# A change to a kernel

A Trainium2 kernel in Tile. Each change is traced through the code before it is run; then its result is given, and at the end why.

## The inputs

From the reference program:

~~~python
D_MODEL = 1024
BATCH = 1
SEQ = 512
DEPTH = 2
GRID_W = 64
CTX_LEN = 256
QBLOCK = 128
ROPE_THETA = 10000.0
NORM_EPS = 1e-6
NEG_INF = -1e30
DIFF_HEADS = 4
DIFF_QK_DIM = 32
DIFF_V_DIM = 64
SWA_Q_HEADS = 4
SWA_KV_HEADS = 2
SWA_HEAD_DIM = 64
WINDOW = 128
MLA_HEADS = 4
MLA_Q_RANK = 192
MLA_KV_RANK = 128
MLA_NOPE_DIM = 64
MLA_ROPE_DIM = 32
MLA_V_DIM = 64
GQA_Q_HEADS = 4
GQA_KV_HEADS = 2
GQA_HEAD_DIM = 64
FFN_DIM = 2816
CONV_WIDTH = 3
N_MOD = 6
DIFF_COLS = 4 * DIFF_HEADS * DIFF_QK_DIM + DIFF_HEADS * DIFF_V_DIM
SWA_COLS = (SWA_Q_HEADS + 2 * SWA_KV_HEADS) * SWA_HEAD_DIM
MLA_COLS = MLA_Q_RANK + MLA_KV_RANK + MLA_ROPE_DIM
GQA_COLS = (GQA_Q_HEADS + 2 * GQA_KV_HEADS) * GQA_HEAD_DIM
IN_COLS = DIFF_COLS + SWA_COLS + MLA_COLS + GQA_COLS
MIX_WIDTH = (DIFF_HEADS * DIFF_V_DIM + SWA_Q_HEADS * SWA_HEAD_DIM
             + MLA_HEADS * MLA_V_DIM + GQA_Q_HEADS * GQA_HEAD_DIM)
kernel_name = "hybrid_head_group_diffusion_trunk"
def setup_inputs(seed: int = 0) -> dict:
    key = jax.random.key(seed)
    keys = iter(jax.random.split(key, 32))
    L, D = DEPTH, D_MODEL
    def normal(shape, scale):
        return jax.random.normal(next(keys), shape, jnp.float32) * scale
    def gain(shape):
        return 1.0 + normal(shape, 0.05)
    return {
        "x": normal((BATCH, SEQ, D), 1.0),
        "c": normal((BATCH, D), 1.0),
        "ctx": normal((BATCH, CTX_LEN, D), 1.0),
        "c_ctx": normal((D,), 1.0),
        "w_mod": normal((L, D, N_MOD * D), 0.5 * D ** -0.5),
        "b_mod": normal((L, N_MOD * D), 0.01),
        "g_mix_pre": gain((L, D)),
        "g_mix_post": gain((L, D)),
        "g_ffn_pre": gain((L, D)),
        "g_ffn_post": gain((L, D)),
        "w_in": normal((L, D, IN_COLS), D ** -0.5),
        "diff_lam_q1": normal((L, DIFF_QK_DIM), 0.1),
        "diff_lam_k1": normal((L, DIFF_QK_DIM), 0.1),
        "diff_lam_q2": normal((L, DIFF_QK_DIM), 0.1),
        "diff_lam_k2": normal((L, DIFF_QK_DIM), 0.1),
        "diff_g_sub": gain((L, DIFF_V_DIM)),
        "swa_sink": normal((L, SWA_Q_HEADS), 1.0),
        "mla_g_q": gain((L, MLA_Q_RANK)),
        "mla_g_kv": gain((L, MLA_KV_RANK)),
        "mla_w_uq": normal((L, MLA_Q_RANK, MLA_HEADS * (MLA_NOPE_DIM + MLA_ROPE_DIM)), MLA_Q_RANK ** -0.5),
        "mla_w_ukv": normal((L, MLA_KV_RANK, MLA_HEADS * (MLA_NOPE_DIM + MLA_V_DIM)), MLA_KV_RANK ** -0.5),
        "gqa_g_q": gain((L, GQA_HEAD_DIM)),
        "gqa_g_k": gain((L, GQA_HEAD_DIM)),
        "w_out": normal((L, MIX_WIDTH, D), MIX_WIDTH ** -0.5),
        "ffn_w_up": normal((L, D, 2 * FFN_DIM), D ** -0.5),
        "ffn_conv_w": normal((L, CONV_WIDTH, 2 * FFN_DIM), CONV_WIDTH ** -0.5),
        "ffn_conv_b": normal((L, 2 * FFN_DIM), 0.01),
        "ffn_w_down": normal((L, FFN_DIM, D), FFN_DIM ** -0.5),
    }
def setup_inputs(seed=0):
    import zlib
    import numpy as np
    out = dict(_drawn_inputs(seed))
    spreads = {}
    factors = {'g_mix_pre': 2.896,
     'g_ffn_post': 2.824,
     'diff_lam_k1': 3.392,
     'diff_lam_q2': 6.309,
     'diff_lam_k2': 8.0,
     'diff_g_sub': 13.042,
     'swa_sink': 64.0,
     'mla_g_q': 8.0,
     'mla_g_kv': 6.954,
     'gqa_g_q': 8.0,
     'gqa_g_k': 8.0,
     'ffn_conv_b': 8.0}
    for name, (base, spread) in spreads.items():
        noise = np.random.default_rng([zlib.crc32(name.encode()), seed]).standard_normal(out[name].shape)
        drawn = base * np.exp(spread * noise) if base else spread * noise
        out[name] = jnp.asarray(drawn.astype(out[name].dtype))
    for name, factor in factors.items():
        out[name] = (out[name] * factor).astype(out[name].dtype)
    return out
~~~

## The kernel

This version passes the check below. Parts that the changes do not touch are left out, as marked.

~~~python
import math
from contextlib import ExitStack
import numpy as np
import concourse.bacc as bacc
import concourse.bass as bass
import concourse.tile as tile
from concourse import mybir
from concourse.bass_utils import run_bass_kernel_spmd
F32 = mybir.dt.float32
F32R = mybir.dt.float32r
AF = mybir.ActivationFunctionType
ALU = mybir.AluOpType
AX = mybir.AxisListType
PSUM = bass.MemoryType.PSUM
DRAM = bass.MemoryType.DRAM
P = 128
D = 1024
KD = D // P
S = 512
C = 256
T = S + C
L = 2
FFN = 2816
NF = FFN // P
EPS = 1e-6
NEG = -1e30
def _rot_rows(nheads, dim, half):
    n = dim // 4
    return [(h, a, half, i) for h in range(nheads) for a in range(2) for i in range(n)]
def _rot_cols(base, heads, dim):
    n = dim // 4
    out = []
    for half in range(2):
        for h in heads:
            for a in range(2):
                for i in range(n):
                    out.append(base + h * dim + a * 2 * n + half * n + i)
    return out
# ... lines 39 to 58 left out
DQ0, DK0, DQ1, DK1, SQ0, SQ1, SK, GQ0, GQ1, GK, ML0, ML1, ML2 = range(13)
def _take(w, cols):
    cols = np.asarray(cols)
    out = np.zeros(w.shape[:-1] + (len(cols),), w.dtype)
    ok = cols >= 0
    out[..., ok] = w[..., cols[ok]]
    return out
def _ktiles(w):
    lead = w.shape[:-2]
    k = w.shape[-2] // P
    return np.moveaxis(w.reshape(lead + (k, P, w.shape[-1])), -3, -2)
def _col(v):
    lead = v.shape[:-1]
    return np.moveaxis(v.reshape(lead + (v.shape[-1] // P, P)), -1, 0).reshape(P, -1)
PC_LAYER = {}
_o = 0
for _n, _w in (("gmp", 8), ("gmo", 8), ("gfp", 8), ("gfo", 8), ("bm", 48), ("w0", 44), ("w1", 44), ("w2", 44),
               ("cb", 44), ("gsub", 1), ("gq", 1), ("gk", 1), ("mq", 2), ("mkv", 1), ("sink", 4)):
    PC_LAYER[_n] = (_o, _w)
    _o += _w
PC_N = _o
def _tables():
# ... lines 81 to 83 left out
    def make(dim):
        n = dim // 4
        inv = (np.float32(10000.0) ** (-np.arange(n, dtype=np.float32) / np.float32(n))).astype(np.float32)
        r = np.arange(64) % (2 * n)
        a, i = r // n, r % n
        ang = np.where(a[:, None] == 0, row[None], col[None]).astype(np.float32) * inv[i][:, None]
        c, s = np.cos(ang).astype(np.float32), np.sin(ang).astype(np.float32)
        return np.concatenate([c, c], 0), np.concatenate([s, -s], 0)
# ... lines 92 to 99 left out
    m[:, 4] = np.where(k <= q, 0.0, NEG)
    mask = np.ascontiguousarray(m[:, 1:6]).reshape(P, 5 * P)
    sel = np.zeros((P, 4), np.float32)
    r = np.arange(P)
    for h in range(2):
        sel[:, h] = (r % 64) // 32 == h
        sel[:, 2 + h] = r // 64 == h
    return rope, mask, sel
def host_arrays(inp):
    f = {k: np.asarray(v) for k, v in inp.items()}
    a = {}
    xt = np.concatenate([f["x"][0].T, f["ctx"][0].T], 1)
    a["xt"] = xt.reshape(KD, P, T).transpose(1, 0, 2)
    a["cv"] = np.broadcast_to(np.stack([f["c"][0], f["c_ctx"]])[None], (P, 2, D))
# ... lines 114 to 116 left out
    a["winv"] = np.stack([_ktiles(_take(wi, t)) for t in (vd, vs)], 1)
    a["xn"] = np.concatenate([f["x"][0], f["ctx"][0]], 0).reshape(T // P, P, D)
    a["ct"] = np.stack([f["c"][0], f["c_ctx"]], 1).reshape(KD, P, 2).transpose(1, 0, 2)
    wm = f["w_mod"][0][:, :2 * D].reshape(KD, P, 2, 4, 256).transpose(3, 1, 0, 2, 4)
# ... lines 121 to 123 left out
    qn = [h * 96 + d for h in range(4) for d in range(64)]
    uqc = _take(uq, qn + [c + 64 if True else 0 for c in _rot_cols_mla()])
    uqp = np.zeros((L, 256, 384), np.float32)
    uqp[:, :192] = uqc
# ... lines 128 to 134 left out
    def put(name, l, v):
        o, w = PC_LAYER[name]
        pc[l][:, o:o + w] = np.asarray(v).reshape(P, w)
    r = np.arange(P)
    d64 = (r % 32) // 16 * 32 + (r // 64) * 16 + (r % 16)
    for l in range(L):
# ... lines 141 to 155 left out
        put("mkv", l, f["mla_g_kv"][l])
        put("sink", l, np.broadcast_to(f["swa_sink"][l][None], (P, 4)))
    a["pc"] = pc
    lam = np.stack([f["diff_lam_q1"], f["diff_lam_k1"], f["diff_lam_q2"], f["diff_lam_k2"]], 1)
    a["lam"] = np.broadcast_to(lam[None], (P,) + lam.shape)
    a["rope"], a["mask"], a["sel"] = _tables()
    a["ident"] = np.eye(P, dtype=np.float32)
    return {k: np.ascontiguousarray(v) for k, v in a.items()}
def _rot_cols_mla():
    out = []
    for half in range(2):
        for h in range(4):
            for ax in range(2):
                for i in range(8):
                    out.append(h * 96 + ax * 16 + half * 8 + i)
    return out
I32 = mybir.dt.int32
PB, PP = (5, 5), (3, 3)
ORDER = ("DQ0 DK0 late +4 Vd DQ1 SK d0 mask DK1 +3 SQ0 d1 +1 GK Vs +6 GQ0 SQ1 d2 cs0 cs1 GQ1 cs2 cs3 d3 +4 mla cg0 cg1 "
         "cg2 +4 mla cg3 +2 mla cl0 cl1 cl2 cl3 s0 s1 ctx s2 s3 g0 g1 g2 g3 l0 l1 l2 l3 rest out",
         "DQ0 Vd DK0 DK1 GQ0 mask Vs DQ1 SQ1 d0 SK d1 d2 GK GQ1 SQ0 d3 s0 s1 s2 mla mla g0 g1 g2 s3 mla out g3 "
         "l0 l1 l2 l3")
class Hidden:
    def __init__(self, pool, x=True, c=True):
        if x:
            self.x = [pool.tile([P, KD, S], F32R, tag="hx", name="hx") for _ in range(2)]
        if c:
            self.c = [pool.tile([P, KD, C], F32R, tag="hc", name="hc") for _ in range(2)]
    def seg(self, part, k, o, n):
        return self.x[part][:, k, o:o + n] if o < S else self.c[part][:, k, o - S:o - S + n]
class Prog:
    def __init__(self, tc, I, out, dump=None):
        self.tc, self.nc, self.I, self.out = tc, tc.nc, I, out
        self.dump = dump or {}
        self.ps = {}
    def pcc(self, l, name, j=0, n=1):
        o, _ = PC_LAYER[name]
        return self.pc[l][:, o + j:o + j + n]
    def split(self, src, hi, lo, eng):
        self.nc.scalar.activation(out=hi, in_=src, func=AF.Copy)
        eng.tensor_tensor(out=lo, in0=src, in1=hi.bitcast(F32), op=ALU.subtract)
    def weights(self, src, cols, pool=None, tags=("wh", "wl"), bufs=2, eng=None, raw="wr"):
        nc = self.nc
        raw = (self.wp if raw == "wr" else pool).tile([P, 1024], F32, tag=raw, bufs=2, name="wr")
        self.gate = nc.sync.dma_start(out=raw[:, :cols], in_=src)
        hi = (pool or self.wp).tile([P, 1024], F32R, tag=tags[0], bufs=bufs, name="wh")
        lo = (pool or self.wp).tile([P, 1024], F32R, tag=tags[1], bufs=bufs, name="wl")
        self.split(raw[:, :cols], hi[:, :cols], lo[:, :cols], eng or nc.gpsimd)
        return hi, lo
    def mm3(self, ps, lh, ll, rh, rl, first, last):
        mm = self.nc.tensor.matmul
        mm(ps, lh, rh, start=first, stop=False)
        mm(ps, lh, rl, start=False, stop=False)
        mm(ps, ll, rh, start=False, stop=last)
    def bank(self, tag):
        p, n, tag = (self.ps[tag] + (tag,))[:3]
        return p.tile([P, 512], F32, tag=tag, bufs=n, name=tag)
    def psum(self, st, name, **tags):
        p = st.enter_context(self.tc.tile_pool(name=name, bufs=1, space=PSUM, reuse_waits="tile"))
        self.ps.update({k: (p, v) for k, v in tags.items()})
    def wide(self, name, tag="A"):
        p, n = self.ps[tag]
        return p.tile([P, 1024], F32, tag=tag, bufs=n, name=name)
    def rsqrt(self, ss, n, inv):
        nc = self.nc
        v, y, w = (self.sp.tile([P, 12], F32, tag=t, bufs=2, name=t)[:, :n] for t in ("rs_v", "rs_y", "rs_w"))
# ... lines 222 to 233 left out
    def bcast(self, cols, nt, tag):
        ps = self.bank(tag)
        for t in range(nt):
            self.nc.tensor.matmul(ps[:, t * P:(t + 1) * P], cols(t), self.ident, start=True, stop=True)
        return ps
    def run(self):
        tc, nc, I = self.tc, self.nc, self.I
        with ExitStack() as st:
            cp = st.enter_context(tc.tile_pool(name="const", bufs=1))
# ... lines 243 to 246 left out
            self.wp = st.enter_context(tc.tile_pool(name="wp", bufs=2))
            self.hp = st.enter_context(tc.tile_pool(name="hp", bufs=2))
            self.sp = st.enter_context(tc.tile_pool(name="small", bufs=2))
            self.dp = st.enter_context(tc.tile_pool(name="dram", bufs=1, space=DRAM))
            self.xs = self.dp.tile([T // P, P, D], F32, name="xs")
            self.ys = [self.dp.tile([KD, P, T], F32, name=f"ys{l}") for l in range(L)]
            self.fc = self.dp.tile([C // P, P, D], F32, name="fc")
# ... lines 254 to 256 left out
    def layer(self, l, h):
# ... lines 258 to 260 left out
        with ExitStack() as st:
            with tc.tile_pool(name=f"mixa{l}", bufs=1, reuse_waits="tile") as ma:
                with ExitStack() as s2:
                    sp = s2.enter_context(ExitStack())
                    self.psum(sp, f"psM{l}", A=2, pj=1, po=1, tp=2)
                    if l == 0:
                        with tc.tile_pool(name="pre", bufs=1, reuse_waits="tile") as fp:
                            h = self.start(ma, fp)
                    self.mb = s2.enter_context(tc.tile_pool(name=f"mixb{l}", bufs=1, reuse_waits="tile"))
                    sq = s2.enter_context(ExitStack())
                    self.mq = sq.enter_context(tc.tile_pool(name=f"mixp{l}", bufs=1, reuse_waits="tile"))
                    self.mix(l, h, S if l else T, ma, sp, sq)
                self.psum(st, f"psD{l}", dn=2)
                with ExitStack() as s2:
                    self.psum(s2, f"psT{l}", tr=4)
                    h, up = self.wout(l, tiles, ma, s2.enter_context(tc.tile_pool(name=f"wo{l}", bufs=1, reuse_waits="tile")))
            with tc.tile_pool(name=f"ffn{l}", bufs=1, reuse_waits="tile") as fp:
                return self.ffn_main(l, tiles, fp, h, up)
    def start(self, ma, fp):
        nc, I, cp = self.nc, self.I, self.cp
        self.mods = [cp.tile([P, 6, KD, 2], F32, name=f"mods{l}") for l in range(L)]
        self.pc = [cp.tile([P, PC_N], F32, name=f"pc{l}") for l in range(L)]
        self.ident = cp.tile([P, P], F32, name="ident")
        self.onesp = cp.tile([P, P], F32, name="ones")
        self.ones = self.onesp[:, 0:1]
        nc.vector.memset(self.onesp, 1.0)
        ct = cp.tile([P, KD, 2], F32, name="ct")
# ... lines 288 to 290 left out
        def load(c):
            for k in (0, 4):
                w = fp.tile([P, 4, 512], F32, tag="wm0", bufs=4, name="wm0")
                self.gate = nc.sync.dma_start(out=w, in_=I["wm0"][c, :, k:k + 4])
                wm[c, k] = w
# ... lines 296 to 305 left out
        sc = self.sp.tile([P, KD, 2], F32, tag="sc0", bufs=1, name="sc0")
        sqs = [ma.tile([P, 6, 512], F32, tag="v", bufs=2, name="sqs") for _ in range(2)]
# ... lines 308 to 321 left out
        def shift(k, o, n):
            v = 0 if o < S else 1
            m = xt[k][:, o:o + n]
            b, a = self.mods[0][:, 0, k, v:v + 1], sc[:, k, v:v + 1]
            nc.scalar.activation(out=m, in_=m, func=AF.Identity, bias=b, scale=a)
            self.split(m, h.seg(0, k, o, n), h.seg(1, k, o, n), nc.gpsimd if v and k % 2 == 0 else nc.vector)
        ctr = fp.tile([P, KD, 4], F32R, name="ctr")
        self.split(ct, ctr[:, :, 0:2], ctr[:, :, 2:4], nc.vector)
        fold = fp.tile([4, 2], F32, name="fold")
# ... lines 331 to 333 left out
        for c in range(4):
# ... lines 335 to 355 left out
            row = fp.tile([4, 512], F32, tag="row", bufs=1, name="row")
# ... lines 357 to 378 left out
    def late(self):
        nc, I, cp = self.nc, self.I, self.cp
        self.identr = cp.tile([P, P], F32R, name="identr")
        nc.vector.tensor_copy(self.identr, self.ident)
        self.sel = cp.tile([P, 4], F32, name="sel")
        nc.sync.dma_start(out=self.sel, in_=I["sel"])
        for l in range(1, L):
            nc.sync.dma_start(out=self.pc[l], in_=I["pc"][l])
        self.lams()
    def dump_hl(self, name, h, n):
        o = self.dump[name]
        for k in range(KD):
            for x in range(2):
                for a, b in ((0, S), (S, C)):
                    self.nc.gpsimd.dma_start(out=o[x * D + k * P:x * D + (k + 1) * P, a:a + b], in_=h.seg(x, k, a, b).bitcast(F32))
    def lams(self):
        nc, cp = self.nc, self.cp
        lv = self.sp.tile([P, L, 4, 32], F32, tag="lamv", bufs=1, name="lamv")
        nc.sync.dma_start(out=lv, in_=self.I["lam"])
        self.lam, self.gsub = [], []
        for l in range(L):
            li = 0.8 - 0.6 * math.exp(-0.3 * l)
            pr = self.sp.tile([P, 2, 32], F32, tag="lpr", bufs=1, name="lpr")
            nc.vector.tensor_tensor(out=pr, in0=lv[:, l, 0:4:2, :], in1=lv[:, l, 1:4:2, :], op=ALU.mult)
            s = self.sp.tile([P, 2], F32, tag="ls", bufs=1, name="ls")
            nc.vector.tensor_reduce(out=s, in_=pr, axis=AX.X, op=ALU.add)
            nc.scalar.activation(out=s, in_=s, func=AF.Exp)
            lam = cp.tile([P, 1], F32, name=f"lam{l}")
# ... lines 407 to 409 left out
            g = cp.tile([P, 1], F32, name=f"gs{l}")
            nc.vector.tensor_scalar(out=g, in0=self.pcc(l, "gsub"), scalar1=1.0 - li, scalar2=None, op0=ALU.mult)
            self.gsub.append(g)
    def cond(self, fp):
        cb = [fp.tile([P, D], F32, name=f"cb{v}") for v in range(2)]
        for v in range(2):
            self.nc.sync.dma_start(out=cb[v], in_=self.I["cv"][:, v])
            self.nc.scalar.activation(out=cb[v], in_=cb[v], func=AF.Silu)
        return cb
    def mod_steps(self, fp, l, chunks, cb, bufs=2, vs=(0, 1), pool=lambda f, v: False):
        nc = self.nc
        out = []
        def one(ch, f, v, raw, last):
            m = self.mods[l][:, ch, f, v:v + 1]
            if pool(f, v):
                nc.gpsimd.tensor_tensor(out=raw, in0=raw, in1=cb[v], op=ALU.mult)
                nc.scalar.activation(out=raw, in_=raw, func=AF.Copy, accum_out=m)
            else:
                j = raw if last else fp.tile([P, D], mybir.dt.bfloat16, tag="junk", bufs=1, name="junk")
                nc.vector.scalar_tensor_tensor(out=j, in0=raw, scalar=1.0, in1=cb[v], op0=ALU.mult, op1=ALU.mult, accum_out=m)
        def step(ch, f, vv):
            def go():
                raw = fp.tile([P, D], F32, tag="wm", bufs=bufs, name="wm")
                nc.sync.dma_start(out=raw, in_=self.I["wmod"][l, ch, f])
                for v in vv:
                    one(ch, f, v, raw, v == vv[-1])
                m = self.mods[l][:, ch, f, 0:len(vv)]
                nc.vector.tensor_tensor(out=m, in0=m, in1=self.pcc(l, "bm", ch * KD + f).to_broadcast([P, len(vv)]), op=ALU.add)
            return go
# ... lines 439 to 442 left out
    def rms(self, src, pool):
        junk = pool.tile([P, D], mybir.dt.bfloat16, tag="sj", bufs=1, name="sj")
        ss = self.sp.tile([P, 1], F32, tag="ss", bufs=4, name="ss")
        self.nc.scalar.activation(out=junk, in_=src, func=AF.Square, accum_out=ss)
        return self.rsqrt(ss, 1, 1.0 / D)
    def gates(self, l, kind, t, cg, pool, bufs):
        nc = self.nc
        v = t >= 4
        if v not in cg:
            c = self.sp.tile([P, KD], F32, tag="gate", bufs=2, name="gate")
            nc.vector.tensor_tensor(out=c, in0=self.mods[l][:, 2 if kind == "mix" else 5, :, int(v)],
                                    in1=self.pcc(l, "gmo" if kind == "mix" else "gfo", 0, KD), op=ALU.mult)
            dg = pool.tile([P, D], F32, tag="dgs", bufs=1, name="dgs").rearrange("p (k f) -> p k f", k=KD)
            nc.gpsimd.tensor_tensor(out=dg, in0=self.ident.unsqueeze(1).to_broadcast([P, KD, P]),
                                    in1=c.unsqueeze(2).to_broadcast([P, KD, P]), op=ALU.mult)
            cg[v] = pool.tile([P, D], F32, tag="cg", bufs=bufs, name="cg")
# ... lines 459 to 463 left out
    def coefs(self, l, kind, tiles):
        c0, out = (0 if kind == "mix" else 3), {}
        for v in sorted({int(t >= 4) for t in tiles}, reverse=True):
            sc = self.sp.tile([P, KD], F32, tag="coef", bufs=2, name="coef")
            self.nc.vector.scalar_tensor_tensor(out=sc, in0=self.mods[l][:, c0 + 1, :, v], scalar=1.0,
                                                in1=self.pcc(l, "gmp" if kind == "mix" else "gfp", 0, KD), op0=ALU.add, op1=ALU.mult)
            out[v] = (sc, self.mods[l][:, c0, :, v])
        return out
    def post_norm(self, y, cg, xsrc, dst, pool, eng):
        nc = self.nc
        x = pool.tile([P, D], F32, tag="xr", bufs=2, name="xr")
        nc.sync.dma_start(out=x, in_=xsrc)
        rs = self.rms(y, pool)
        nc.vector.scalar_tensor_tensor(out=dst, in0=y, scalar=rs, in1=cg, op0=ALU.mult, op1=ALU.mult)
        eng.tensor_tensor(out=dst, in0=dst, in1=x, op=ALU.add)
    def pre_norm(self, x, t, coef, h, pool):
        rs = self.rms(x, pool)
        xn = pool.tile([P, D], F32, tag="dgs", bufs=1, name="xn")
        self.nc.scalar.activation(out=xn, in_=x, func=AF.Copy, scale=rs)
        return lambda: self.by_feature(xn, t, coef, h, pool)
    def by_feature(self, x, t, coef, h, pool):
        nc = self.nc
        sc, sh = coef
        o = t * P if t < 4 else (t - 4) * P
        hi, lo = (a[:, :, o:o + P] for a in (h.x if t < 4 else h.c))
        for i in (0, 4):
            ps = self.bank("tr")
            m = pool.tile([P, 4, P], F32, tag="m", bufs=2, name="m")
# ... lines 492 to 500 left out
    def proj(self, l, m, h, n, mp, early=False, scale=1.0, sq=None):
# ... lines 502 to 504 left out
        p = self.mq.tile([P, T], F32, tag="p", bufs=PP[self.l], name="p")
# ... lines 506 to 516 left out
    def rope(self, p, tab, mp, rows=None):
        nc = self.nc
        ct, st = (self.ropet[:, 0], self.ropet[:, 1]) if tab == 64 else (self.ropet[:, 2], self.ropet[:, 3])
        u = self.mq.tile([P, T], F32, tag="u", bufs=1, name="u")[:, :S]
# ... lines 521 to 530 left out
    def hilo(self, p, n, mp, a=0, b=P):
        f = self.mq.tile([P, 2, T], F32R, tag="f", bufs=1, name="f")
        hi, lo = f[:, 0], f[:, 1]
        self.split(p[a:b, :n], hi[a:b, :n], lo[a:b, :n], self.nc.gpsimd)
        return hi, lo
    def scratch(self):
        return self.dp.tile([2, P, T], F32, tag="sc", bufs=16, name="sc")
    def op(self, mp):
        return mp.tile([P, 2, T], F32R, tag="op", bufs=4, name="op")
    def headnorm(self, p, n, g, selcol, mp, pattern, tag, ut):
        nc = self.nc
        nt = n // P
        sq = self.mb.tile([P, T], F32, tag=ut, bufs=self.nb, name="sq")
        nc.scalar.activation(out=sq[:, :n], in_=p[:, :n], func=AF.Square)
        ss = self.bank(tag)
        for t in range(nt):
            nc.tensor.matmul(ss[:, 2 * t:2 * t + 2], sq[:, t * P:(t + 1) * P], self.sel[:, selcol:selcol + 2], start=True, stop=True)
        rs = self.rsqrt(ss[:, :2 * nt], 2 * nt, 1.0 / 64)
        self.spread(p, n, rs, g, pattern, mp, tag, ut)
    def spread(self, p, n, rs, g, pattern, mp, tag, ut):
        nc = self.nc
        nt = n // P
        le = (self.mq if ut == "u" else self.mb).tile([P, T], F32, tag=ut, bufs=1 if ut == "u" else self.nb, name="le")
# ... lines 554 to 562 left out
    def fullnorm(self, p, n, rs, g):
        for o, w in ((0, S), (S, C)):
            if o < n:
                rb = self.bcast(lambda t: rs[:, o // P + t:o // P + t + 1].to_broadcast([P, P]), w // P, "pj")
                self.nc.vector.scalar_tensor_tensor(out=p[:, o:o + w], in0=p[:, o:o + w], scalar=g, in1=rb[:, :w], op0=ALU.mult, op1=ALU.mult)
    def vweights(self, l, j):
        return [self.weights(self.I["winv"][l, j][:, 4 * i:4 * i + 4].rearrange("p k c -> p (k c)"), 1024,
                             eng=None if l or j else self.nc.vector) for i in range(2)]
    def vpair(self, ps, t0, ws, h):
        mm = self.nc.tensor.matmul
        for t in (t0, t0 + 1):
            o = ps[:, t % 2 * 256:(t % 2 + 1) * 256]
            for k in range(KD):
                wh, wl = (a[:, (k % 4) * 256:(k % 4 + 1) * 256] for a in ws[k // 4])
                hh, hl = (h.seg(x, k, t * P, P) for x in range(2))
                mm(o, hh, wh, start=k == 0, stop=False)
                mm(o, hh, wl, start=False, stop=False)
                mm(o, hl, wh, start=False, stop=k == KD - 1)
    def vproj(self, l, j, h, mp):
        vt = mp.tile([P, 6, 4, 2, 64], F32R, tag="v", bufs=2, name="vt")
        ws, done = self.earlyv if self.earlyv else (self.vweights(l, j), {})
        self.earlyv = None
        for t in ((4, 0, 2) if l else (0, 2, 4)):
            ps = done.get(t)
            if ps is None:
                ps = self.bank("pj" if l or j else "tp")
                self.vpair(ps, t, ws, h)
            self.vsplit(vt, t, ps)
        return vt
    def vsplit(self, vt, t, ps):
        src = ps.rearrange("p (t d) -> p t d", d=64)
        hi, lo = (vt[:, t:t + 2, :, x, :].rearrange("p t h d -> p (t h) d") for x in range(2))
        self.nc.scalar.activation(out=hi, in_=src, func=AF.Copy)
        self.nc.vector.tensor_tensor(out=lo, in0=src, in1=hi.bitcast(F32), op=ALU.subtract)
    def sums(self, parts, n, sel, width):
        nc = self.nc
        nt, w = n // P, sel.shape[1]
        ss = self.bank("pj")
        for t in range(nt):
            for i, (s, rows) in enumerate(parts):
                nc.tensor.matmul(ss[:, w * t:w * (t + 1)], s[:rows, t * P:(t + 1) * P], sel[:rows], start=i == 0, stop=i == len(parts) - 1)
        return self.rsqrt(ss[:, :w * nt], w * nt, 1.0 / width)
    def factors(self, rs, n, scale, name):
        f = self.sp.tile([P, 2, 12], F32, tag=name, bufs=2, name=name)
        self.nc.vector.tensor_scalar(out=f[:, 0, :n], in0=rs, scalar1=scale, scalar2=None, op0=ALU.mult)
        self.nc.vector.tensor_scalar(out=f[:, 1, :n], in0=rs, scalar1=-scale, scalar2=None, op0=ALU.mult)
        return f
    def rot(self, l, m, h, n, mp):
        nc = self.nc
        tab = 32 if m <= DK1 else 64
        early = m in (DQ0, DK0)
        sq = fac = None
        if m in (GK, GQ0, GQ1):
            sq = self.mq.tile([P, T], F32, tag="u", bufs=1, name="sq")
        if m in (GQ0, GQ1):
            p = self.proj(l, m, h, n, mp, scale=self.pcc(l, "gq"), sq=sq)
            fac = self.factors(self.sums([(sq, P)], n, self.sel[:, 0:2], 64), 2 * n // P, 0.125, "fq")
        elif m == GK:
            p = self.proj(l, m, h, n, mp, sq=sq)
            rs = self.sums([(sq, P)], n, self.sel[:, 0:2], 64)
            yield
            self.spread(p, n, rs, self.pcc(l, "gk"), 32, mp, "pj", "u")
        else:
            p = self.proj(l, m, h, n, mp, early, {DQ0: 32 ** -0.5, DQ1: 32 ** -0.5, SQ0: 0.125, SQ1: 0.125}.get(m, 1.0))
        self.rope(p, tab, mp)
        f = self.hilo(p, n, mp)
        sc = self.scratch()
# ... lines 630 to 634 left out
    def load32(self, sc, j, n, mp, order):
        o = self.op(mp)
        for b, hl in enumerate(order):
            self.gate = self.nc.sync.dma_start(out=o[32 * b:32 * b + 32, :, :n].bitcast(F32),
                                   in_=sc[hl, 64 * j:64 * j + 64, :n].rearrange("(j r) n -> r j n", r=32))
        return o
    def loadq(self, sc, c, mp):
        o = self.op(mp)
        for hl in range(2):
            self.nc.sync.dma_start(out=o[64 * hl:64 * hl + 64, :, c].bitcast(F32), in_=sc[hl, :, c].rearrange("(j r) n -> r j n", r=64))
        return o
    def loadk(self, sc, j, c, mp):
        o = self.op(mp)
        for b in range(2):
            self.gate = self.nc.sync.dma_start(out=o[64 * b:64 * b + 64, :, c].bitcast(F32), in_=sc[:, 64 * j:64 * j + 64, c].rearrange("h r n -> r h n"))
        return o
    def loadm(self, sc, r, rs, a, c, mp):
        o = self.op(mp)
        self.nc.sync.dma_start(out=o[0:64, :, c].bitcast(F32), in_=sc[:, 64 * r:64 * r + 64, c].rearrange("h r n -> r h n"))
        self.gate = self.nc.sync.dma_start(out=o[64:96, :, c].bitcast(F32), in_=rs[:, a:a + 32, c].rearrange("h r n -> r h n"))
        return o
    def softmax(self, mp, passes, qcol, keys, fac, sink=None, mask=None):
# ... lines 657 to 659 left out
        base = 0
        if mask is not None:
            base = S - (nk - C)
            segs = [(base, S - base, k0), (S, C, S)]
# ... lines 664 to 667 left out
        for o, w, c0 in segs:
            msk = mask is not None and o < S
            for i, (q, k, rows) in enumerate(passes):
                nc.tensor.matmul(full[:, o:o + w], q[:rows, qcol:qcol + P], k[:rows, c0:c0 + w], start=i == 0,
                                 stop=i == len(passes) - 1 and not msk)
            if msk:
                nc.tensor.matmul(full[:, o:o + w], self.identr, self.mask[:, mask:mask + w], start=False, stop=True)
        ps = full[:, base:base + nk]
        st = self.sp.tile([P, 4], F32, tag="st", bufs=8, name="st")
        mx, nm, rs, es = (st[:, i:i + 1] for i in range(4))
        if fac is None:
            nc.vector.tensor_reduce(out=nm, in_=ps[:, :nk], axis=AX.X, op=ALU.max, negate=True)
            if sink is not None:
                nc.vector.tensor_scalar(out=nm, in0=nm, scalar1=sink[1], scalar2=None, op0=ALU.min)
            scale = 1.0
        else:
# ... lines 684 to 686 left out
        pt = self.mb.tile([P, T], F32, tag="P", bufs=self.nb, name="P")
        nc.scalar.activation(out=pt[:, :nk], in_=ps[:, :nk], func=AF.Exp, bias=nm, scale=scale, accum_out=rs)
        if sink is not None:
            nc.scalar.activation(out=es, in_=sink[0], func=AF.Exp, bias=nm, scale=1.0)
            nc.vector.tensor_tensor(out=rs, in0=rs, in1=es, op=ALU.add)
        nc.vector.reciprocal(out=rs, in_=rs)
        return pt, rs
    def attend(self, l, mp, passes, vt, vh, yrow, y, chunks, fac=None, sink=None, banded=False, after=None, late=False):
        nc = self.nc
        for c in chunks:
            ctxq = c == 2
            keys = (S, C) if ctxq else ((c * P, 3 * P + C) if banded else (0, T))
            kts = [4, 5] if ctxq else ([c, c + 1, c + 2, 4, 5] if banded else list(range(6)))
            pos = {kt: i * P for i, kt in enumerate(kts)}
            ptile = []
            for j in range(2):
                qt = 2 * c + j
                m = (2 - qt + c) * P if banded and not ctxq else None
                fc = fac and fac(qt)
                a, ra = self.softmax(mp, passes[0], qt * P, keys, fc, sink, m)
                nk = keys[1]
                if len(passes) == 2:
                    b, rb = self.softmax(mp, passes[1], qt * P, keys, fc, sink, m)
                    nc.gpsimd.tensor_scalar(out=b[:, :nk], in0=b[:, :nk], scalar1=rb, scalar2=self.lam[l], op0=ALU.mult, op1=ALU.mult)
                    nc.vector.scalar_tensor_tensor(out=a[:, :nk], in0=a[:, :nk], scalar=ra, in1=b[:, :nk], op0=ALU.mult, op1=ALU.subtract)
                else:
                    eng = nc.vector if self.side else nc.gpsimd
                    eng.tensor_scalar(out=a[:, :nk], in0=a[:, :nk], scalar1=ra, scalar2=1.0, op0=ALU.mult, op1=ALU.mult)
                ptile.append(a)
            self.flush()
            self.beside(5.2)
            self.values(c, kts, pos, ptile, vt, vh, yrow, y)
            self.beside(5.2)
        if after and late:
            self.tail.append(after)
        elif after:
            after()
    def flush(self):
        while self.tail:
            self.tail.pop(0)()
    def beside(self, us):
        self.due += us
        while self.side and self.due > 0:
            self.due -= next(self.side, 1e9)
            if self.due < -1e8:
                self.side = None
    def values(self, c, kts, pos, ptile, vt, vh, yrow, y):
        nc = self.nc
        po = self.bank("po")
        n = 0
        total = 2 * len(kts)
        for i in range(0, len(kts), 2):
            pair = kts[i:i + 2]
            w = len(pair) * 256
            tp = self.bank("tp")
            for a, kt in enumerate(pair):
                for j in range(2):
                    nc.tensor.transpose(tp[:, a * 256 + j * P:a * 256 + (j + 1) * P], ptile[j][:, pos[kt]:pos[kt] + P], self.ident)
            ph = self.mb.tile([P, 512], F32R, tag="pth", bufs=4, name="pth")
            pl = self.mb.tile([P, 512], F32R, tag="ptl", bufs=4, name="ptl")
            self.split(tp[:, :w], ph[:, :w], pl[:, :w], nc.vector)
            for a, kt in enumerate(pair):
                vw = vt[:, kt, vh].rearrange("p x d -> p (x d)")
                for t in (ph, pl):
                    nc.tensor.matmul(po[:, :256], vw, t[:, a * 256:(a + 1) * 256], start=n == 0, stop=n == total - 1)
                    n += 1
        tmp = self.mb.tile([P, 256], F32, tag="to", bufs=1, name="to")[yrow:yrow + 64]
        dst = y[yrow:yrow + 64, c * 256:(c + 1) * 256]
        nc.scalar.activation(out=tmp, in_=po[64:128, :256], func=AF.Copy)
        nc.scalar.activation(out=dst, in_=po[0:64, :256], func=AF.Copy)
        nc.gpsimd.tensor_tensor(out=dst, in0=dst, in1=tmp, op=ALU.add)
    def yout(self, l, kt, y, c):
        self.nc.sync.dma_start(out=self.ys[l][kt][:, c], in_=y[:, c])
    def ytile(self, mp):
        return self.mb.tile([P, T], F32, tag="y", bufs=2, name="y")
    def mix(self, l, h, TQ, mp, sp, sq):
        tc, nc, I = self.tc, self.nc, self.I
        self.ropet = self.mq.tile([P, 4, S], F32, name="ropet")
        with tc.issue_after(self.gate.ins):
            nc.sync.dma_start(out=self.ropet, in_=I["rope"])
        nsink = self.sp.tile([P, 4], F32, tag="nsink", bufs=1, name="nsink")
        nc.vector.tensor_scalar(out=nsink, in0=self.pcc(l, "sink", 0, 4), scalar1=-1.0, scalar2=None, op0=ALU.mult)
        self.streams(l, h, TQ, mp, nsink, sp, sq)
    def streams(self, l, h, TQ, mp, nsink, sp, sq):
        sc, v, y, fac = {}, {}, {}, {}
        keys = (DK0, DK1, SK, GK)
        def P_(*ms):
            for m in ms:
                if isinstance(m, int):
                    g = self.rot(l, m, h, T if m in keys else TQ, mp)
                    if m == GK:
                        next(g)
                        held.append(g)
                        continue
                    sc[m], fac[m] = next(g)
                    while held:
                        sc[GK], _ = next(held.pop())
                else:
                    v[m] = self.vproj(l, "ds".index(m), h, mp)
        ops = {}
        held = []
        self.side, self.due = None, 0.0
        full = range(TQ // 256)
        X, CT = slice(0, S), slice(S, T)
        def diff(hd):
            half, hh = divmod(hd, 2)
            if hh == 0:
                y["d"] = self.ytile(mp)
            q = self.load32(sc[(DQ0, DQ1)[half]], hh, TQ, mp, (0, 0, 1, 1))
            k = self.load32(sc[(DK0, DK1)[half]], hh, T, mp, (0, 1, 0, 1))
            def fin(yt=y["d"]):
                self.headnorm(yt, TQ, self.gsub[l], 2, mp, 64, "po", "P")
                self.yout(l, half, yt, slice(0, TQ))
            self.attend(l, mp, [[(q[:, m], k[:, m], P)] for m in range(2)], v["d"], hd, 64 * hh, y["d"], full, after=fin if hh else None, late=True)
        def grouped(kind, hd, chunks, cq, ck):
            j, r = divmod(hd, 2)
            kb, qb = (SK, (SQ0, SQ1)[j]) if kind == "s" else (GK, (GQ0, GQ1)[j])
            if r == 0:
                ops[kind, "k"] = self.loadk(sc[kb], j, ck, mp)
                ops[kind, "q"] = self.loadq(sc[qb], cq, mp)
                y[kind] = self.ytile(mp)
            q, k = ops[kind, "q"], ops[kind, "k"]
            ps = [[(q[:, r], k[:, 0], P), (q[:, r], k[:, 1], P)]]
            after = (lambda yt=y[kind]: self.yout(l, (2 if kind == "s" else 6) + j, yt, cq)) if r else None
            if kind == "s":
                self.attend(l, mp, ps, v["s"], j, 64 * r, y[kind], chunks, sink=(self.pcc(l, "sink", hd), nsink[:, hd:hd + 1]), banded=True, after=after)
            else:
                fq = fac[qb]
                self.attend(l, mp, ps, v["s"], 2 + j, 64 * r, y[kind], chunks, lambda t: [fq[:, i, 2 * t + r:2 * t + r + 1] for i in range(2)], after=after)
        def stage():
            return self.mb.tile([P, T], F32, tag="P", bufs=self.nb, name="yr")
        def latent(hd, chunks, cq, ck):
            pr, r = divmod(hd, 2)
            if r == 0:
                y["m"] = self.ytile(mp)
            k = self.loadm(mla["k"][pr], r, mla["kr"], 0, ck, mp)
            q = self.loadm(mla["q"][pr], r, mla["qr"], 32 * hd, cq, mp)
            self.attend(l, mp, [[(q[:, 0], k[:, 0], 96), (q[:, 0], k[:, 1], 96), (q[:, 1], k[:, 0], 96)]], mla["v"], hd,
                        64 * r, y["m"], chunks, lambda t: [mla["f"][:, i, t:t + 1] for i in range(2)],
                        after=(lambda yt=y["m"]: self.yout(l, 4 + pr, yt, cq)) if r else None)
            if hd == 1 and cq == X:
                self.out_operands(l, mp, S, "v", lambda: self.wp.tile([P, 1024], F32, tag="wr", bufs=2, name="yr"))
        rest = []
        def more(k):
            if l:
                return
            with self.tc.issue_after(self.gate.ins):
                if not rest:
                    rest.extend(self.mod_steps(self.mq, 0, (2, 4, 3), self.cb, 3, pool=lambda f, v: v))
                    self.left = 3 * KD
                for _ in range(k):
                    if self.left:
                        rest[3 * KD - self.left]()
                        self.left -= 1
        def mask():
            raw = self.mq.tile([P, T], F32, tag="p", bufs=PP[self.l], name="mraw")
            self.mask = self.mb.tile([P, 5 * P], F32R, name="mask")
            self.nc.sync.dma_start(out=raw[:, :5 * P], in_=self.I["mask"])
            self.nc.gpsimd.tensor_copy(self.mask, raw[:, :5 * P])
        mla = {}
        ms = self.mla(l, h, TQ, mp, mla)
        def late():
            with self.tc.issue_after(self.gate.ins):
                if not l:
                    self.cb = self.cond(self.mq)
                self.late()
        def first_out():
            self.wo = [self.weights(self.I["wout"][l, k], D) for k in self.order[:2]]
        def mla_step():
            self.flush()
            next(ms)
        def ctx():
            self.flush()
            sq.close()
            sp.close()
            self.psum(sp, f"psN{l}", A=2, pj=2, po=1, tp=1)
            self.ps["tr"] = self.ps["pj"] + ("pj",)
            self.side = self.context(l)
        def side_rest():
            self.beside(1e6)
        blocks = ("DQ0", "DK0", "DQ1", "DK1", "SQ0", "SQ1", "SK", "GQ0", "GQ1", "GK")
        for step in ORDER[l].split():
            a, b = step[0], step[1:]
            if step in blocks:
# ... lines 871 to 873 left out
            elif b[-1:].isdigit():
                a, hd, part = (b[0], int(b[1:]), ((2,), CT, CT)) if a == "c" else (a, int(b), ((0, 1), X, slice(0, T)))
                {"d": lambda hd, *_: diff(hd), "l": latent, "s": lambda *x: grouped("s", *x), "g": lambda *x: grouped("g", *x)}[a](hd, *part)
            else:
                {"Vd": lambda: P_("d"), "Vs": lambda: P_("s"), "late": late, "mask": mask, "mla": mla_step, "out": first_out,
                 "ctx": ctx, "rest": side_rest}[step]()
        self.flush()
        for _ in range(4):
            self.out_operands(l, mp, S, "op", stage)
    def rot_scratch(self, f, n, a, rows, w):
        sc = self.scratch()
        nc = self.nc
        for hl in range(2):
            for x in range(2):
                if rows == 64:
                    nc.sync.dma_start(out=sc[hl].rearrange("(j x i) n -> x j i n", x=2, i=16)[x][:, :, :n], in_=f[hl][64 * x:64 * x + 64, :n].bitcast(F32))
                else:
                    nc.sync.dma_start(out=sc[hl, 16 * x:16 * x + 16, :n], in_=f[hl][64 + 32 * x:80 + 32 * x, :n].bitcast(F32))
        return sc
    def mla(self, l, h, TQ, mp, res):
        nc, I = self.nc, self.I
        sk = self.mq.tile([P, T], F32, tag="u", bufs=1, name="sk")
        ckv = self.proj(l, ML2, h, T, mp, sq=sk)
        rkv = self.sums([(sk, P)], T, self.ones, 128)
        sq = self.mq.tile([P, 2, T], F32, tag="f", bufs=1, name="sq")
        c1 = self.proj(l, ML1, h, T, mp, scale=self.pcc(l, "mq", 1), sq=sq[:, 1])
        self.fullnorm(ckv, T, rkv, self.pcc(l, "mkv"))
        c0 = self.proj(l, ML0, h, TQ, mp, scale=self.pcc(l, "mq"), sq=sq[:, 0])
        res["f"] = self.factors(self.sums([(sq[:, 0], P), (sq[:, 1], 64)], TQ, self.ones, 192), TQ // P, 96 ** -0.5, "fm")
        tmp = [self.hp.tile([P, KD * S], F32R, tag="hx", name="mt") for _ in range(2)]
        kvh, kvl, cqh, cql = (tmp[0][:, i * T:(i + 1) * T] for i in range(4))
        cq = [(cqh, cql), [tmp[1][:, i * T:(i + 1) * T] for i in range(2)]]
        self.split(ckv, kvh, kvl, nc.vector)
        self.rope(c1, 32, mp, rows=64)
# ... lines 908 to 911 left out
        vt = mp.tile([P, 6, 4, 2, 64], F32R, tag="v", bufs=2, name="vt")
        for t in range(6):
# ... lines 914 to 916 left out
            c = slice(t * P, (t + 1) * P)
            self.mm3(o, kvh[:, c], kvl[:, c], wkh[:, 256:512], wkl[:, 256:512], True, True)
            if t % 2:
                self.vsplit(vt, t - 1, ps)
        res["v"] = vt
        self.split(c0[:, :TQ], cqh[:, :TQ], cql[:, :TQ], nc.vector)
        self.split(c1[:64, :TQ], *(a[:64, :TQ] for a in cq[1]), nc.vector)
        res["k"] = []
        for pr in range(2):
            m = slice(pr * P, (pr + 1) * P)
            res["k"].append(self.parts(lambda ps, o, w: self.mm3(ps[:, :w], wkh[:, m], wkl[:, m], kvh[:, o:o + w], kvl[:, o:o + w], True, True), T, mp))
        yield
        wqh, wql = self.weights(I["wuq"][l].rearrange("p k c -> p (k c)"), 768)
        def up(ps, o, w, m):
            for k in range(2):
                c = slice(k * 384 + m * P, k * 384 + (m + 1) * P)
                r = P if k == 0 else 64
                self.mm3(ps[:, :w], wqh[:r, c], wql[:r, c], cq[k][0][:r, o:o + w], cq[k][1][:r, o:o + w], k == 0, k == 1)
        qr = self.mq.tile([P, T], F32, tag="p", bufs=PP[self.l], name="qr")
        for o, w in ((0, S), (S, C)):
# ... lines 937 to 944 left out
    def parts(self, make, n, mp):
        nc = self.nc
        f = self.mq.tile([P, 2, T], F32R, tag="f", bufs=1, name="f")
        for o, w in ((0, S), (S, C)):
            if o < n:
                ps = self.bank("pj")
                make(ps, o, w)
                self.split(ps[:, :w], f[:, 0, o:o + w], f[:, 1, o:o + w], nc.vector)
        sc = self.scratch()
        nc.sync.dma_start(out=sc[:, :, :n].rearrange("h p n -> p h n"), in_=f[:, :, :n].bitcast(F32))
        return sc
    def token_mm(self, ps, ah, al, bh, bl, first, last):
        mm = self.nc.tensor.matmul
        for i, (a, b) in enumerate(((ah, bh), (ah, bl), (al, bh))):
            for c in (slice(0, 512), slice(512, 1024)):
                mm(ps[:, c], a, b[:, c], start=first and i == 0, stop=last and i == 2)
    order = (0, 1, 2, 3, 6, 7, 4, 5)
    def out_operands(self, l, mp, TQ, tag, stage):
        if not self.yh or len(self.yh) == KD:
            self.yh = {}
        t = self.op(mp).rearrange("p x n -> p (x n)") if tag == "op" else mp.tile([P, 4 * T], F32R, tag="v", bufs=2, name="yv")
        for i in range(0, t.shape[1] // T, 2):
            k = self.order[len(self.yh)]
            self.yh[k] = hi, lo = [t[:, (i + x) * T:(i + x + 1) * T] for x in range(2)]
            raw = stage()
            self.nc.sync.dma_start(out=raw[:, :TQ], in_=self.ys[l][k][:, :TQ])
            self.split(raw[:, :TQ], hi[:, :TQ], lo[:, :TQ], self.nc.vector)
    def wout(self, l, tiles, ma, wop):
        nc, I = self.nc, self.I
        TQ = P * len(tiles)
# ... lines 975 to 977 left out
        self.out_operands(l, ma, TQ, "v", lambda: wop.tile([P, D], F32, tag="x1", bufs=2, name="yr"))
# ... lines 979 to 984 left out
        for i, t in enumerate(tiles):
# ... lines 986 to 993 left out
            x = wop.tile([P, D], F32, tag="x1", bufs=2, name="x1")
# ... lines 995 to 1012 left out
    def up_part(self, m, ps, w, h, *segs):
        hi, lo = w
        for o, n in segs:
            for k in range(KD):
                hh, hl = (h.seg(x, k, o, n) for x in range(2))
                self.mm3(ps[:, o % S:o % S + n], hi[:, k * P:(k + 1) * P], lo[:, k * P:(k + 1) * P], hh, hl, k == 0, k == KD - 1)
    def conv(self, l, m, ps, W, pool):
        nc = self.nc
        u = pool.tile([P, W], F32, tag="ut", bufs=4, name="ut")
        nc.scalar.activation(out=u, in_=ps[:, :W], func=AF.Identity, bias=self.pcc(l, "cb", m), scale=self.pcc(l, "w1", m))
        nc.vector.scalar_tensor_tensor(out=u[:, 1:W], in0=ps[:, 0:W - 1], scalar=self.pcc(l, "w0", m), in1=u[:, 1:W],
                                       op0=ALU.mult, op1=ALU.add)
        nc.vector.scalar_tensor_tensor(out=u[:, 0:W - 1], in0=ps[:, 1:W], scalar=self.pcc(l, "w2", m), in1=u[:, 0:W - 1],
                                       op0=ALU.mult, op1=ALU.add)
        return u
    def glu(self, uv, W, pool, bufs):
        nc = self.nc
        a, v = uv
        nc.scalar.activation(out=a, in_=a, func=AF.Silu)
        nc.vector.tensor_tensor(out=a, in0=a, in1=v, op=ALU.mult)
        gh, gl = (pool.tile([P, W], F32R, tag=t, bufs=bufs, name=t) for t in ("gh", "gl"))
        self.split(a, gh, gl, nc.gpsimd)
        return gh, gl
    def context(self, l):
        nc, I = self.nc, self.I
        ct = (4, 5)
        with self.tc.tile_pool(name="cw", bufs=1, reuse_waits="tile") as pool:
            yc = pool.tile([P, KD, 2, C], F32R, name="yc")
            for i in range(0, KD, 2):
                k = self.order[i]
                raw = pool.tile([P, 2, C], F32, tag="yr", bufs=2, name="yr")
# ... lines 1044 to 1055 left out
            for t in ct:
                x = pool.tile([P, D], F32, tag="x1", bufs=2, name="x1")
# ... lines 1058 to 1063 left out
        with self.tc.tile_pool(name="cf", bufs=1, reuse_waits="tile") as pool:
            acc = {t: pool.tile([P, D], F32, tag="acc", bufs=2, name="acc") for t in ct}
# ... lines 1066 to 1094 left out
    def ffn_main(self, l, tiles, fp, h, early):
        nc, I = self.nc, self.I
        last = l == L - 1
        acc = {t: fp.tile([P, D], F32, tag="x", bufs=6, name="acc") for t in tiles}
# ... lines 1099 to 1104 left out
        up = su.enter_context(self.tc.tile_pool(name=f"up{l}", bufs=1, reuse_waits="tile"))
        for gi, sz in enumerate(sizes):
# ... lines 1107 to 1131 left out
            if fin:
                su.close()
                self.psum(su, f"psU{l}", tr=4)
                up = su.enter_context(self.tc.tile_pool(name=f"fin{l}", bufs=1, reuse_waits="tile"))
# ... lines 1136 to 1142 left out
            for t in both if fin else tiles:
                if t >= 4:
                    y = fp.tile([P, D], F32, tag="x", bufs=6, name="acc")
# ... lines 1146 to 1169 left out
        if not last:
            self.earlyv = self.vweights(l + 1, 0), {}
            raw = self.wp.tile([P, 1024], F32, tag="wr", bufs=2, name="vr")
# ... lines 1173 to 1181 left out
def kernel(**inputs):
    arrays = host_arrays(inputs)
    nc = bacc.Bacc("TRN2", target_bir_lowering=False, num_devices=1, dynamic_dma_scratch_size=1024)
    I = {k: nc.dram_tensor(k, a.shape, mybir.dt.from_np(a.dtype), kind="ExternalInput").ap() for k, a in arrays.items()}
    out = nc.dram_tensor("out", [S // P, P, D], F32, kind="ExternalOutput").ap()
    with tile.TileContext(nc, schedule_with_timeline_sim=True) as tc:
        Prog(tc, I, out).run()
    r = run_bass_kernel_spmd(nc, [arrays], core_ids=[0])
    o = np.asarray(r.results[0]["out"])
    return o.reshape(1, S, D)
~~~

## The check

Each version is built for the chip and then run in the instruction-level simulator with its race detector on. The run must end, and the outputs must be finite and agree with the reference within bounds. A version can fail by a data race, a semaphore race, a deadlock, NaN or inf, wrong values, a read of memory that it has not written, or a refusal by the build. The simulator fills memory that was never written with NaN and refuses most reads of bytes that still belong to an earlier tile. Tile gives a tile its slot at its first write; tiles of one tag take their slots in the order in which the code first writes them, while other ready work may be reordered; a deadlock over slots is found when the kernel is built.

## Change 1, to the kernel above

~~~diff
--- before.py
+++ after.py
@@ -171,8 +171,8 @@
     return out
 I32 = mybir.dt.int32
 PB, PP = (5, 5), (3, 3)
-ORDER = ("DQ0 DK0 late +4 Vd DQ1 SK d0 mask DK1 +3 SQ0 d1 +1 GK Vs +6 GQ0 SQ1 d2 cs0 cs1 GQ1 cs2 cs3 d3 +4 mla cg0 cg1 "
-         "cg2 +4 mla cg3 +2 mla cl0 cl1 cl2 cl3 s0 s1 ctx s2 s3 g0 g1 g2 g3 l0 l1 l2 l3 rest out",
+ORDER = ("DQ0 DK0 late +4 Vd DQ1 SK d0 mask DK1 +3 SQ0 d1 +1 GK Vs +6 GQ0 SQ1 d2 cs0 cs1 GQ1 d3 +4 mla s0 cs2 cs3 s1 mla cg0 cg1 "
+         "s2 cg2 cg3 +4 mla cl0 cl1 s3 cl2 cl3 g0 +2 ctx g1 g2 g3 l0 l1 l2 l3 rest out",
          "DQ0 Vd DK0 DK1 GQ0 mask Vs DQ1 SQ1 d0 SK d1 d2 GK GQ1 SQ0 d3 s0 s1 s2 mla mla g0 g1 g2 s3 mla out g3 "
          "l0 l1 l2 l3")
 class Hidden:
@@ -714,9 +714,9 @@
                     eng.tensor_scalar(out=a[:, :nk], in0=a[:, :nk], scalar1=ra, scalar2=1.0, op0=ALU.mult, op1=ALU.mult)
                 ptile.append(a)
             self.flush()
-            self.beside(5.2)
+            self.beside(7.0)
             self.values(c, kts, pos, ptile, vt, vh, yrow, y)
-            self.beside(5.2)
+            self.beside(7.0)
         if after and late:
             self.tail.append(after)
         elif after:
~~~

### Trace

1. The hunks.
 - The `ORDER[0]` string: the layer-0 steps are resequenced. `cs2 cs3` move from before `d3` to after the first `mla`. The main-part steps `s0`, `s1`, `s2`, `s3` and `g0` are interleaved with the context-part steps `cs*`, `cg*`, `cl*`. `+2` moves to just before `ctx`, and `g0` is also before it. This touches `ops["s",...]`, `ops["g",...]`, `y[...]`, tag `op` (4 slots), tag `y` (2 slots), and the `mq` and PSUM pools that `ctx` closes.
 - `beside(5.2)` becomes `beside(7.0)` twice.

2. Are all `+k` steps kept? Old: 4+3+1+6+4+4+2 = 24. New: 4+3+1+6+4+4+2 = 24, which equals `self.left = 3 * KD`. All fall before `ctx`, which closes `sq` and with it the pool `self.mq` that holds the `wm` tiles. This closes.

3. Are the context heads all finished before `self.context(l)` is created? `cs0..3`, `cg0..3` and `cl0..3` all precede `ctx`. The `cl` steps follow the third `mla`, as before. The body of `context` is left out, but its position relative to these writers is kept.

4. Does `d3` still own its operands? `diff` builds fresh `q` and `k`, and `y["d"]` is its own dictionary key, set at `d2`. `fin` binds `yt=y["d"]` and goes to `self.tail`; the next `mla_step` calls `self.flush()`. `v["d"]` is last read in `d3`, before the second `mla` allocates `vt` under tag `v`. This closes.

5. Slots of tag `y` (2): the order of requests is d2, cs0, s0, cs2, cg0, s2, cg2, cl0, and so on. The cs0 tile ends with cs1's `yout`, so s0 can take it; the d2 tile ends with `fin`, flushed at the first `mla`, so cs2 can take it. The s0 tile has only s0 as a user if step 7 holds, so cg0 can take it; s2 takes the cs2 tile after s1. cg2 then takes cg0's tile after cg1, and cl0 takes cg2's after cg3, while s2's waits for s3. No request waits on a later step.

6. Slots of tag `op` (4), two per request: s0, cs2, cg0, s2, cg2, cl0, cl1. At most two pairs are live at a time, for example s2's pair held until s3 beside cg2's and then cl0's. Each new pair replaces one whose last reader was written earlier. No cycle is seen.

7. Which tiles does `s1` use? The dispatcher maps `cs2` to `a='s'`, `hd=2`, `part=((2,), CT, CT)`, so main and context parts share the key `"s"`. In `grouped`, `if r == 0:` assigns `ops[kind, "k"]`, `ops[kind, "q"]` and `y[kind]`.
 - `s0`: hd 0, j=0, r=0. It loads k over 0:768 and q over 0:512, for head group 0.
 - `cs2`: hd 2, j=1, r=0. It overwrites all three keys. `loadk(sc[SK], 1, CT)` writes only `o[..., :, 512:768]`; `loadq(sc[SQ1], CT)` likewise; `y["s"]` is a new tile.
 - `cs3`: r=1, same tiles, columns 512:768. Correct.
 - `s1`: hd 1, j=0, r=1. It allocates nothing and takes `q, k = ops[kind, "q"], ops[kind, "k"]`, which are now cs2's.

8. What does `s1` read there? Chunks are (0, 1). For c=0, j=0: qt=0, so `q[:rows, qcol:qcol + P]` is columns 0:128 of `q[:, 1]`. `keys` is (0, 640), base = 512-384 = 128, and the first segment reads `k[:, 0:384]`. cs2's DMAs wrote only columns 512:768 of these tiles. So both operands of the matmul are bytes that nobody wrote under this tile; the slot either was never written there or holds an earlier `op` tile's data (such as one `diff` loaded). The last trip, qt=3, reads q columns 384:512 and, with c=1, k columns 128:512: again unwritten. No line writes columns 0:512 between `cs2` and `s1`.

9. The same mix-up continues: `s1` writes rows 64:128 of cs2's `y`, columns 0:512, then `yout(l, 2, yt, X)` sends all 128 rows, of which rows 0:64 in X were never written there. s0's result never leaves its tile.

10. Do other pairs break? `s2 cg2 cg3 ... s3`: only `g` and `m` keys change between s2 and s3, so that pair is intact. `cg0 cg1` and `cg2 cg3` have only `s2` between, and `cl0 cl1`, `cl2 cl3` are unbroken. `g0 +2 ctx g1`: no grouped call on `g` lies between. `beside(7.0)` only adds to `self.due` and advances the generator that `ctx` puts in `self.side`.

11. Weighing: slot order gives no build deadlock on the printed lines. The fault in `s1` is certain on every schedule, since it is fixed by Python dictionary order. The first matmul of `s1` reads `op` columns that its tile never received, before any value could reach the output comparison; the `yout` fault comes later. Forecast: a refused read of unwritten or stale tile bytes.

Verdict before the run: it reads memory that it has not written, or goes out of bounds (chance of passing: 3 in 100).

### Result

The version read memory that it had not written, or went out of bounds.

~~~text
RuntimeError: Attempt to read data for sbuf tensor op_3152 (id: 438) accessed memory that's potentially conflicting with
  - op_2457 (line 539, 
~~~

## Trying a fix

Steps 7 and 8 found it: `op_3152` fits cs2's operand, read by `s1` outside 512:768, and `op_2457` is an earlier tile from `self.op`, line 539; the message is cut there. Keys need the part as well. Separate keys keep the new interleaving and also mend step 9's `y`.

~~~diff
--- before.py
+++ after.py
@@ -803,15 +803,15 @@
             kb, qb = (SK, (SQ0, SQ1)[j]) if kind == "s" else (GK, (GQ0, GQ1)[j])
             if r == 0:
-                ops[kind, "k"] = self.loadk(sc[kb], j, ck, mp)
-                ops[kind, "q"] = self.loadq(sc[qb], cq, mp)
-                y[kind] = self.ytile(mp)
-            q, k = ops[kind, "q"], ops[kind, "k"]
+                ops[kind, chunks, "k"] = self.loadk(sc[kb], j, ck, mp)
+                ops[kind, chunks, "q"] = self.loadq(sc[qb], cq, mp)
+                y[kind, chunks] = self.ytile(mp)
+            q, k = ops[kind, chunks, "q"], ops[kind, chunks, "k"]
             ps = [[(q[:, r], k[:, 0], P), (q[:, r], k[:, 1], P)]]
-            after = (lambda yt=y[kind]: self.yout(l, (2 if kind == "s" else 6) + j, yt, cq)) if r else None
+            after = (lambda yt=y[kind, chunks]: self.yout(l, (2 if kind == "s" else 6) + j, yt, cq)) if r else None
             if kind == "s":
-                self.attend(l, mp, ps, v["s"], j, 64 * r, y[kind], chunks, sink=(self.pcc(l, "sink", hd), nsink[:, hd:hd + 1]), banded=True, after=after)
+                self.attend(l, mp, ps, v["s"], j, 64 * r, y[kind, chunks], chunks, sink=(self.pcc(l, "sink", hd), nsink[:, hd:hd + 1]), banded=True, after=after)
             else:
                 fq = fac[qb]
-                self.attend(l, mp, ps, v["s"], 2 + j, 64 * r, y[kind], chunks, lambda t: [fq[:, i, 2 * t + r:2 * t + r + 1] for i in range(2)], after=after)
+                self.attend(l, mp, ps, v["s"], 2 + j, 64 * r, y[kind, chunks], chunks, lambda t: [fq[:, i, 2 * t + r:2 * t + r + 1] for i in range(2)], after=after)
         def stage():
             return self.mb.tile([P, T], F32, tag="P", bufs=self.nb, name="yr")
~~~

`s1` now finds s0's operands and `y`, while `cs3` finds those of `cs2`. At most two pairs need the four `op` slots and two tiles the two `y` slots: `cg0` follows the last use of both earlier pairs, and `cl0` replaces cg2's beside s2's. No tile grows. The remaining risk is a fault in the left-out part of `context` or `mla` under the new order and pacing, which the first stop hid; that risk looks moderate. Chance of passing: 82 in 100.

The patched version passed the check.

The run confirms the separate keys, with no fault from the new order or `beside(7.0)`, though neither hunk ran alone and nothing ran on a chip. The patch cures the fault: `s1` uses what `s0` loaded. It adds no wait by hand and gives up no part of the change, but both pairs now hold all four `op` slots. `latent` still keys `y["m"]` without the part; mend it too if a latent pair is ever split.

## Why change 1 failed

The deciding rule comes from the code: an r=1 head uses whatever its key last received. Before the change `s0 s1` and each `cs` pair ran with no other `s` step between, so one key for both parts was enough.

By the code a chip would be harmed too (not run): `s1` would multiply another tile's data, and `s0`'s result would never be stored.

The trace in hindsight. The forecast was right, and by the real cause. Step 7 decided it by asking which tiles `s1` inherits; step 8 gave the columns, though its k start rests on the left-out unpacking of `keys` in `softmax`. The result settles step 8's either-or: the bytes belonged to an earlier `op` tile. The `yout` fault of step 9 has the same cause, and the patched version does not have it, since `y` is keyed by `chunks` too. That version's pass with the same order and `beside(7.0)` also bears out the conclusion of steps 5 and 6 that no slot request deadlocks, though not their exact walks, since there the `s0` tiles live until `s1`.

To carry over. When a change reorders steps that pass tiles through a shared dictionary, list for each step that loads nothing which earlier step last wrote its key, and check that this step loaded both the columns and the head group that it needs. Matching columns alone are not enough, since another group's tiles would give wrong values without a refused read.
